# A change to a kernel

A Trainium2 kernel in Tile. Each change is traced through the code before it is run; then its result is given, and at the end why.

## The inputs

From the reference program:

~~~python
D_MODEL = 1024
BATCH = 1
SEQ = 512
DEPTH = 1
GRID_W = 64
CTX_LEN = 256
EPS = 1e-6
N_MOD = 6
SSD_EXPAND = 2
D_SSD = SSD_EXPAND * D_MODEL
SSD_HEADDIM = 64
SSD_HEADS = D_SSD // SSD_HEADDIM
SSD_GROUPS = 4
SSD_HPG = SSD_HEADS // SSD_GROUPS
SSD_STATE = 128
SSD_CONV = 3
SSD_CHUNK = 128
D_BC = SSD_GROUPS * SSD_STATE
D_XBC = D_SSD + 2 * D_BC
DT_MIN = 1e-3
DT_MAX = 1e-1
ATT_HEADS = 16
ATT_KV_HEADS = 4
ATT_GROUP = ATT_HEADS // ATT_KV_HEADS
ATT_HEADDIM = 64
WINDOW = 128
ATT_BLOCK = 128
D_Q = ATT_HEADS * ATT_HEADDIM
D_KV = ATT_KV_HEADS * ATT_HEADDIM
ROPE_BASE = 10000.0
D_FF = 2816
FFN_CONV = 3
N_BRANCH = 2
Z0 = 0
XBC0 = Z0 + D_SSD
DT0 = XBC0 + D_XBC
Q0 = DT0 + 2 * SSD_HEADS
K0 = Q0 + D_Q
V0 = K0 + D_KV
G0 = V0 + D_KV
D_IN = G0 + N_BRANCH * D_MODEL
DEPTH_2 = 4
N_MIXERS = 3
N_SGU_LAYERS = (DEPTH_2 + 2) // 3
N_RWKV_LAYERS = (DEPTH_2 + 1) // 3
N_MLA_LAYERS = DEPTH_2 // 3
RMS_EPS = 1e-6
SGU_WIDTH = 2 * D_MODEL
SGU_CHUNK = 128
SGU_GROUPS = 8
MLA_ROPE = 64
def setup_inputs(seed=0):
    out = dict(first_inputs(seed))
    for name, value in second_inputs(seed + 1).items():
        if name != "x":
            out[name + "_2"] = value
    return out
def setup_inputs(seed=0):
    import zlib
    import numpy as np
    out = dict(_drawn_inputs(seed))
    spreads = {}
    factors = {'ctx': 3.501,
     'b_mod': 4.769,
     'norm1_g': 3.985,
     'norm2_g': 3.273,
     'ssd_conv_b': 8.0,
     'ssd_d': 26.944,
     'ssd_norm_g': 6.044,
     'att_sink': 8.0,
     'ffn_conv_b': 8.0,
     'ctx_2': 4.617,
     'c_ctx_2': 2.815,
     'sgu_gain_2': 8.0,
     'sgu_b_s_2': 8.0,
     'rwkv_w_lora1_2': 4.47,
     'rwkv_w_lora2_2': 4.64,
     'rwkv_a0_2': 8.0,
     'rwkv_k_k_2': 8.0,
     'rwkv_k_a_2': 8.0,
     'rwkv_ln_gain_2': 8.0,
     'rwkv_ln_bias_2': 8.0,
     'mla_q_norm_2': 8.0,
     'mla_kv_norm_2': 8.0,
     'mla_w_uq_2': 3.778,
     'mla_qk_gain_q_2': 8.0,
     'mla_qk_gain_k_2': 8.0}
    for name, (base, spread) in spreads.items():
        noise = np.random.default_rng([zlib.crc32(name.encode()), seed]).standard_normal(out[name].shape)
        drawn = base * np.exp(spread * noise) if base else spread * noise
        out[name] = __import__('jax').numpy.asarray(drawn.astype(out[name].dtype))
    for name, factor in factors.items():
        out[name] = (out[name] * factor).astype(out[name].dtype)
    return out
~~~

## The kernel

This version passes the check below. Parts that the changes do not touch are left out, as marked.

~~~python
from contextlib import ExitStack
from itertools import chain
import numpy as np
import concourse.bass as bass
import concourse.tile as tile
from concourse import mybir
F32 = mybir.dt.float32
F32R = mybir.dt.float32r
BF16 = mybir.dt.bfloat16
AF = mybir.ActivationFunctionType
ALU = mybir.AluOpType
PSUM = bass.MemoryType.PSUM
DRAM = bass.MemoryType.DRAM
AX = mybir.AxisListType
P = 128
D = 1024
L = 512
LC = 256
# ... lines 19 to 25 left out
class Core:
# ... lines 27 to 54 left out
    def nm(self, s):
        self.uid += 1
        return f"{s}_{self.uid}"
# ... lines 58 to 88 left out
    def mod(self, wsrc, bias, conds, outs, mul=1.0, add=0.0, gain=None):
# ... lines 90 to 101 left out
        for acc, out in zip(accs, outs):
# ... lines 103 to 117 left out
            if gain is not None:
                nc.vector.tensor_tensor(out, out, gain, op=ALU.mult)
        yield
    def pump(self, n=1):
        while n > 0 and self.modq:
            try:
                next(self.modq[0][1])
                n -= 1
            except StopIteration:
                self.modq.pop(0)
# ... lines 128 to 130 left out
    def mod_pe(self, pool, wsrc, bias, conds, outs, add=0.0, gain=None):
        nc = self.nc
        pv = [self.pg.tile([P, L], F32, tag="g", name=self.nm("pmv")) for _ in range(2)]
        for k2 in range(0, KD, 2):
# ... lines 135 to 139 left out
            for k in range(2):
                for w in (hi, lo):
                    for j in range(2):
                        nc.tensor.matmul(pv[j][0:4, :], conds[:, k2 + k, :], w[:, k, j * L:(j + 1) * L],
                                         start=k2 + k == 0 and w is hi, stop=k2 + k == KD - 1 and w is lo)
# ... lines 145 to 150 left out
        for c, out in enumerate(outs):
            nc.vector.scalar_tensor_tensor(out, pt[:, :, c], add, bias, op0=ALU.add, op1=ALU.add)
            nc.vector.tensor_tensor(out, pt[:, :, 2 + c], out, op=ALU.add)
            if gain is not None:
                nc.vector.tensor_tensor(out, out, gain, op=ALU.mult)
    def ss_add(self, accs, b, k, pool, scale=1.0, eng=None, tag="t1"):
# ... lines 157 to 162 left out
        if k == KD - 1:
            accs.append(sq)
# ... lines 165 to 193 left out
    def norm_mod(self, blocks, n, s1, sh, pool, tag, keep=None, dst=None, rs=None):
        nc = self.nc
        if rs is None:
            rs = self.rms_rows(blocks, n, D, pool)
        out = []
        for fb in range(KD):
            t = pool.tile([P, n], F32, tag="t2", bufs=2, name=self.nm("nt"))
            nc.vector.scalar_tensor_tensor(t, blocks[fb], s1[:, fb:fb + 1], rs, op0=ALU.mult, op1=ALU.mult)
            if keep is not None:
                nc.scalar.activation(keep[fb], t, AF.Identity, bias=sh[:, fb:fb + 1])
                continue
            if dst is not None:
# ... lines 206 to 211 left out
            out.append((hi, lo))
        return out
    def gemm(self, ps, w, X, f0, n0=0, n=None, fw=P, k0=0, first=True, last=True):
        kt = w[0].shape[1]
        for k in range(kt):
            x = X[k0 + k]
            b = x if n is None else (x[0][:, n0:n0 + n], x[1][:, n0:n0 + n])
            mm = self.mm3(ps, (w[0][:, k, f0:f0 + fw], w[1][:, k, f0:f0 + fw]), b,
                          first and k == 0, last and k == kt - 1)
        return mm
# ... lines 222 to 225 left out
def sgu_values(K, pool, X, nt, wv, fcs, vs, ssq, outer=(), nv=8):
    nc = K.nc
    for fc in fcs:
        wt = [K.w(wv[fc, a], [P, 4, 256]) for a in range(2)]
        vt = pool.tile([P, nt, 256], F32, tag="v", bufs=nv, name=K.nm("v"))
        jobs = [range(nt)] if fc in outer else [(t,) for t in range(nt)]
        for ts in jobs:
# ... lines 233 to 242 left out
        vs.append(vt)
def sgu_rest(K, pool, x, n, X, vs, ssq, wuz, wout, gain, ws, bs, gate, done=None):
    nc = K.nc
    nt = n // P
    F = 2 * D
# ... lines 248 to 253 left out
    S = []
    for fb in range(16):
# ... lines 256 to 280 left out
        S.append((hi, lo))
        if fb % 4 == 3:
            q = fb // 4
            for o in range(4):
                w = K.w(wout[q, o], [P, 4, 256])
                for j in range(2):
                    fo = o * 2 + j
                    po = K.pg.tile([P, n], F32, tag="g", name=K.nm("po"))
                    K.gemm(po, w, S, j * P, k0=q * 4)
# ... lines 290 to 293 left out
T = L + LC
CH = 64
NS = T // CH
class Rwkv:
    def __init__(self, K, ctx, W):
        self.K, self.W, self.c_h = K, W, ExitStack()
        nc, tc = K.nc, K.tc
        self.keep = keep = ctx.enter_context(tc.tile_pool(name="rk", bufs=1, side="right"))
        for n in ("mu", "w0", "a0", "k_k", "k_a", "ln_gain", "ln_bias", "r_k", "bones2", "rmask"):
            t = keep.tile(list(W[n].shape), F32, name="r_" + n)
# ... lines 304 to 313 left out
        K, nc = self.K, self.K.nc
# ... lines 315 to 320 left out
    def run(self, ctx, ctx_shift, XD, xc_in, gates):
        K, W = self.K, self.W
# ... lines 323 to 325 left out
        FE = [[[dp.tile([P, NS, P], F32, name=f"fe{hp}_{d}{j}") for j in range(2)] for d in range(2)] for hp in range(8)]
        TD = [dp.tile([64, NS, 4, CH], F32, name=f"td{hp}") for hp in range(8)]
        RD = [dp.tile([P, T], F32, name=f"rd{hp}") for hp in range(8)]
        ZD = [dp.tile([P, T], F32, name=f"zd{hp}") for hp in range(8)]
        VT = [dp.tile([T, D], F32, name=f"vt{d}") for d in range(2)]
        KN = [[dp.tile([P, T], F32, name=f"{n}{hp}") for n in ("kd", "nk")] for hp in range(8)]
        XVZ = [[dp.tile([P, T + 1], F32, name=f"x{n}{k}") for k in range(KD)] for n in "vz"]
        gam = self.keep.tile([P, 16, NS], F32, name="gam")
        bon = self.keep.tile([P, 8, NS, 2], F32, name="bon")
        with ExitStack() as c1:
            xa = c1.enter_context(tc.tile_pool(name="rxa", bufs=1))
            K.open_w(c1, 2, 3)
            rf = c1.enter_context(tc.tile_pool(name="rf", bufs=1))
# ... lines 339 to 343 left out
            ri = c_i.enter_context(tc.tile_pool(name="ri", bufs=1, side="right"))
            K.pw = c_s.enter_context(tc.tile_pool(name="rpw", bufs=1, space=PSUM, side="right"))
            with ExitStack() as c2:
                K.open_ps(c2, 4, 3)
                K.pool_w = (0, 1, 2)
                rv, rd = (c2.enter_context(tc.tile_pool(name=n, bufs=1)) for n in ("rv", "rd"))
                late = _rwkv_features(K, xa, rf, rv, rd, ri, X, W, lo1, RD, KN, FE, TD, gam, bon, XVZ, ZD, VT)
        K.pool_w = (2,)
        c_o, c_xc = ExitStack(), ExitStack()
        ok = c_o.enter_context(tc.tile_pool(name="rko", bufs=1))
        O = [ok.tile([P, T], F32, name=f"ro{hp}") for hp in range(8)]
        pool = c_s.enter_context(tc.tile_pool(name="rs1", bufs=1))
        late_pool = c_s.enter_context(tc.tile_pool(name="rs2", bufs=1))
        psc = c_s.enter_context(tc.tile_pool(name="rsc", bufs=1, space=PSUM, side="right"))
        with ExitStack() as c2:
            pool0 = c2.enter_context(tc.tile_pool(name="rs0", bufs=1, side="right"))
            psp = c2.enter_context(tc.tile_pool(name="rsp", bufs=1, space=PSUM))
            scan = _rwkv_scan(K, (pool0, pool, late_pool), psc, psp, W, FE, TD, VT, ZD, O, gam, bon, late)
            next(scan)
        c_i.close()
        K.open_w(ctx, 2, 2, side="right")
        keep = c_xc.enter_context(tc.tile_pool(name="xc", bufs=1, side="right"))
# ... lines 366 to 368 left out
        with ExitStack() as c3:
            K.pg = c3.enter_context(tc.tile_pool(name="re", bufs=3, space=PSUM))
            pool = c3.enter_context(tc.tile_pool(name="ro", bufs=1, side="right"))
            parts = (xc, cgate, CT), (None, gate, LT)
            def gemms(fb):
# ... lines 374 to 376 left out
                def steps():
                    jobs = [(0, 0), (0, 1), (1, 0), (1, 1)]
                    if fb == 0:
                        jobs.remove((0, 1))
                        for k in range(KD):
                            for i, j in jobs:
                                mm = part(i, j, (k,))
                            yield mm
                        jobs, pss[1][0] = [(0, 1)], new(0)
                    for i, j in jobs:
                        yield part(i, j, range(KD))
                def part(i, j, ks):
                    w, sl = ws[j], parts[i][2]
                    for k in ks:
                        mm = K.mm3(pss[j][i], (w[0][:, k, :], w[1][:, k, :]), [x[:, sl] for x in X[k]], k == 0, k == KD - 1)
                    return mm
                return pss, steps()
            X = []
            for fb in range(8):
                if fb == 6:
                    pss, steps = gemms(0)
                    for _ in range(6):
                        mm = next(steps)
                    for rest in scan:
                        pass
                    with tc.issue_after(mm.ins):
# ... lines 403 to 407 left out
                X.append(tuple(pool.tile([P, T], F32R, name=K.nm("ox")) for _ in range(2)))
                K.split(*X[fb], O[fb], fb)
# ... lines 410 to 416 left out
            for fb in range(8):
                if fb % 2 == 0:
                    if fb:
                        pss, steps = gemms(fb)
                    for _ in steps:
                        pass
# ... lines 423 to 434 left out
def _rwkv_proj(K, X, wsrc, l0=LC + 1, last=False):
    pc = K.pg.tile([P, LC], F32, tag="g", name=K.nm("pc"))
    pl = K.pg.tile([P, L], F32, tag="g", name=K.nm("pl"))
    for a in range(2):
        w = K.w(wsrc[a], [P, 4, P])
        K.gemm(pc, w, X, 0, 0, LC, k0=4 * a, first=a == 0, last=a == 1)
        mm = K.gemm(pl, w, X, 0, l0, L, k0=4 * a, first=a == 0, last=a == 1)
    return (pc, pl, mm) if last else (pc, pl)
def _rwkv_project(K, ctx, xa, fp, h, xx, ctx_shift, W, KN, XVZ):
# ... lines 444 to 447 left out
    ALL, XC, XL = slice(0, T + 1), slice(0, LC), slice(LC + 1, T + 1)
# ... lines 449 to 466 left out
    def lora(i, fn):
        X = [variant(4 + i, k, pool) for k in range(KD)]
# ... lines 469 to 482 left out
    XK = [variant(1, k, xa, (XL,)) for k in range(KD)]
    lo1 = [[xa.tile([P, T], F32R, name=f"lo{i}{d}") for d in range(2)] for i in range(2)]
    steps = side()
    def chain(hp, k):
        nc.sync.dma_start(KN[hp][0], k)
        sq = temp("th", "sq")
        nc.scalar.activation(sq, k, AF.Square, scale=nkk_v[:, hp:hp + 1])
        ps = K.pm.tile([P, 12], F32, tag="m", name=K.nm("pkk"))
        for t in range(6):
            nc.tensor.matmul(ps[:, 2 * t:2 * t + 2], sq[:, t * P:(t + 1) * P], W["bones2"], start=True, stop=True)
        rs = K.rs_small(ps, 12, 1.0, 1e-12)
        nc.scalar.activation(sq.rearrange("p (c o) -> p c o", o=64), rs.rearrange("p (c o) -> p c o", o=1).to_broadcast([P, 12, 64]), AF.Copy)
        return hp, k, sq
# ... lines 496 to 522 left out
    next(steps)
    K.pool_w = ()
    jobs = []
    for hp in range(NFIRST, 8):
        if ks:
            jobs = [chain(fb, k) for fb, k in enumerate(ks)]
            ks = ()
        pc, pl, mm = _rwkv_proj(K, XK, W["w_in"][1, hp], last=True)
        with tc.issue_after(mm.ins):
            for job in jobs:
                norm(*job)
        k = temp("ak", "k")
        with tc.high_priority():
            nc.scalar.activation(k[:, CT], pc, AF.Copy)
            nc.scalar.activation(k[:, LT], pl, AF.Copy)
            jobs = [chain(hp, k)]
# ... lines 539 to 541 left out
        if hp in (4, 5):
            next(steps)
    XR = [variant(0, k, xa) for k in range(KD)]
    next(steps)
    norm(*jobs[0])
    return XR, lo1
def _rwkv_features(K, xa, fp, rv, rd, ipool, X, W, lo1, RD, KN, FE, TD, gam, bon, XVZ, ZD, VT):
# ... lines 549 to 570 left out
    def inputs(hp):
        out = []
        for n, src in zip(("k", "nkk", "r"), (*KN[hp], RD[hp])):
            out.append(pool.tile([P, T], F32, tag=n, bufs=1 if n == "k" else 2, name=K.nm(n)))
# ... lines 575 to 579 left out
    def copies(o, ps, d=0):
        for sl, p in ps:
            if (sl is CT) == (d == 0):
# ... lines 583 to 591 left out
    def values(fb):
        ps = list(product(2, fb))
        for d in range(2):
            o = out("pvf")
            copies(o, ps, d)
            for q in range(2):
# ... lines 598 to 602 left out
                nc.sync.dma_start(VT[d][q * 384:(q + 1) * 384, fb * P:(fb + 1) * P].rearrange("(t p) f -> p t f", p=P), v)
    def gates(hp):
# ... lines 605 to 608 left out
        nc.sync.dma_start(ZD[hp], o)
    def load(src):
        X.clear()
        for k in range(KD):
# ... lines 613 to 618 left out
            X.append((hi, lo))
    def fill():
        for fn, src in zip((receptance, values, gates), (None, *XVZ)):
            if src:
                load(src)
            for fb in range(8):
                yield fn(fb)
    def direction(hp, d, k, r, nkk, l2):
# ... lines 627 to 641 left out
        B, KK = slice(d * CH, d * CH + CH), slice(CH - d * CH, P - d * CH)
# ... lines 643 to 664 left out
        for q, n in ((0, 8), (8, 4)):
            pM = K.pm.tile([P, n, CH], F32, tag="m", name=K.nm("pM"))
            for c in range(n):
                for h in range(2):
                    rows = slice(h * 64, h * 64 + 64)
                    mm = nc.tensor.matmul(pM[rows, c, :], bk[rows, q + c, B], ra[rows, q + c, 64:128], start=True, stop=True)
# ... lines 671 to 688 left out
        return mt[1], a, (mm, last)
    def bonus(hp, r, aks):
# ... lines 691 to 696 left out
            nc.tensor.matmul(pb[0:64, c, :], kds[:, c * CH:(c + 1) * CH], W["bones2"], start=True, stop=True)
        nc.vector.tensor_copy(bon[64:128, hp], pb[0:64])
    def inverses(hp):
        while done and done[0][0] <= hp:
            p = done.pop(0)[1]
            yield from inverse(p)
    def inverse(p):
        return _rwkv_inverse(K, ipool, mts[p], TL[p], TV[p], tt, TD[p])
    def diagonal(i):
        return _rwkv_diagonal(K, ipool, MD, TL, TV, i)
    mts, done = {}, []
    filler = fill()
    next(filler)
    nxt = inputs(0)
    for hp in range(8):
        k, nkk, r = nxt
        l2 = K.w(W["lora2"][hp], [P, 4, P])
        for d in range(2):
            oth = slice(64 - d * 64, 128 - d * 64)
            nc.gpsimd.memset(l2[1].bitcast(F32)[oth].rearrange("p (i d) f -> p i d f", d=2)[:, :, d, :], 0.0)
        next(filler, None)
        if hp < 7:
            nxt = inputs(hp + 1)
        next(filler, None)
        with K.tc.high_priority(PRIO):
            d0 = direction(hp, 0, k, r, nkk, l2)
        with K.tc.issue_after(d0[2][0].ins), K.tc.issue_after(d0[2][1].ins):
            for _ in inverses(hp):
                pass
        next(filler, None)
        with K.tc.high_priority(PRIO):
            d1 = direction(hp, 1, k, r, nkk, l2)
            mts[hp], aks, _ = zip(d0, d1)
            bonus(hp, r, aks)
        if 0 < hp < 4:
            for _ in diagonal(hp - 1):
# ... lines 733 to 739 stand in the diff
def _rwkv_diagonal(K, pool, MD, TL, TV, i):
    nc = K.nc
    lm = pool.tile([P, 32, 32], F32, tag="lm", bufs=1, name=K.nm("lm"))
    nc.sync.dma_start(lm, MD.rearrange("p b c d h s t -> (p b c d h) s t")[i * P:(i + 1) * P])
    lw = pool.tile([P, 32, 32], F32, tag="lw", bufs=1, name=K.nm("lw"))
    nc.gpsimd.memset(lw, 0.0)
    nc.gpsimd.memset(lw.rearrange("l s t -> l (s t)")[:, ::33], 1.0)
    for u in range(31, 0, -1):
        tm = pool.tile([P, 16, 17], F32, tag="tm", bufs=2, name=K.nm("tm"))
        tv = tm.rearrange("l a b -> l (a b)")[:, 0:u * (32 - u)].rearrange("l (a b) -> l a b", a=u)
# ... lines 750 to 756 stand in the diff
    u0 = i * P
    while u0 < (i + 1) * P:
        hp, u = divmod(u0, 96)
        n = min(96 - u, (i + 1) * P - u0)
        l0 = u0 - i * P
        nc.sync.dma_start(TL[hp][u:u + n], lw[l0:l0 + n])
        if u < 48:
            m = min(48 - u, n)
            nc.scalar.dma_start(TV[hp][u:u + m], lt[l0:l0 + m])
        u0 += n
    yield
def _rwkv_inverse(K, pool, mts, tl, tv, tt, td):
    nc = K.nc
    for b in range(2):
        nc.sync.dma_start(tt[32 * b:32 * b + 32, :, :, 32 * b:32 * b + 32].rearrange("s c u t -> s (c u) t"),
                          tl[48 * b:48 * b + 48].rearrange("u s t -> s u t"))
    v1 = pool.tile([P, NS, 2, 32], F32, tag="v1", bufs=1, name=K.nm("v1"))
# ... lines 774 to 779 stand in the diff
            pq = K.pw.tile([P, 6, 2, 32], F32, tag="w", name=K.nm("pq"))
            for c in range(6):
                for d in range(2):
                    nc.tensor.matmul(pq[32:64, c, d, :], mts[d][rows, q + c, :], v1[rows, q + c, d, :], start=True, stop=True)
            qs = v1[:, 6 * h:6 * h + 6]
            nc.scalar.activation(qs[32:64], pq[32:64], AF.Copy)
            yield
            pw = K.pw.tile([P, 6, 2, 32], F32, tag="w", name=K.nm("pw"))
            for c in range(6):
                for d in range(2):
                    nc.tensor.matmul(pw[0:32, c, d, :], qs[32:64, c, d, :], tt[32:64, q + c, d * 2 + h, 32:64], start=True, stop=True)
            nc.scalar.activation(tt[0:32, q:q + 6, h::2, 32:64], pw[0:32], AF.Copy)
            yield
    nc.sync.dma_start(td, tt)
def _rwkv_scan(K, pools, psum, psp, W, FE, TD, VT, ZD, O, gam, bon, late):
    nc = K.nc
    pool = pools[1]
    mk = W["rmask"].rearrange("p d (o t) -> p d o t", o=1).to_broadcast([P, 2, 2, P])
    ysv, own = {}, {}
    ZR, VR = (slice(0, 64), slice(64, 128)), (slice(64, 128), slice(0, 64))
    HR = ZR
    def operands(n, q):
        if (n % 2, q) not in own:
            pool = pools[n % 2]
            new = lambda n, *shape: pool.tile([P, 4, 2, *shape], F32, name=K.nm(n))
            ar, zv, td, bk = new("ar", 2, P), new("zv", 2, CH), new("td", 2, CH), new("bk", P)
            for h in range(2):
                nc.gpsimd.memset(ar[HR[1 - h], :, :, h, :], 0.0)
            for d in range(2):
                nc.gpsimd.memset(zv[ZR[d], :, d], 0.0)
                nc.gpsimd.memset(td[ZR[d], :, d], 0.0)
            own[n % 2, q] = ar, zv, td, bk
        return own[n % 2, q]
    def prepare(n, q, hp, seg, out):
        st = slice(seg * 4, seg * 4 + 4)
        ar, zv, td, bk = operands(n, q)
        aqs = []
        out[hp, seg] = ar, aqs, zv, td, bk
        kb = pools[n % 2].tile([P, 4, 2, P], F32, tag="kb", bufs=1, name=K.nm("kb"))
        for d in range(2):
            nc.sync.dma_start(kb[:, :, d, :], FE[hp][d][1][:, st])
            for h in range(2):
                nc.sync.dma_start(ar[HR[h], :, d, h, :], FE[hp][d][0][HR[h], st])
        for d in range(2):
            nc.sync.dma_start(td[VR[d], :, d], TD[hp][:, st, 2 * d:2 * d + 2])
            v = VT[d][seg * 256:seg * 256 + 256, hp * P:(hp + 1) * P].rearrange("(i p) f -> p i f", p=CH)
            nc.sync.dma_start(zv[VR[d], :, d].rearrange("p i h v -> p i (h v)"), v)
        yield
        for d in range(2):
            ks = pools[1].tile([P, 4, P], F32, tag="ks", bufs=2, name=K.nm("ks"))
            pb = psp.tile([P, 4, P], F32, tag="pb", name=K.nm("pb"))
            gc = gam[:, hp * 2 + d, seg * 4:seg * 4 + 4].rearrange("p (c o) -> p c o", o=1)
            nc.gpsimd.tensor_tensor(ks, kb[:, :, d, :], gc.to_broadcast([P, 4, P]), op=ALU.mult)
# ... lines 833 to 848 stand in the diff
        c2 = psum.tile([P, 8, CH], F32, tag="c2", bufs=2, name=K.nm("c2"))
        px, pS, pz, py = c1[:, 0:2], c1[:, 2:4], (c2[:, 0:2], c1[:, 4:6]), c2[:, 2:4]
        for h in range(2):
            for d in range(2):
                nc.tensor.matmul(px[VR[d], h, :], aq[:, d, h, 64:128], zv[:, i, d, h, :], start=True, stop=False)
            for d in range(2):
# ... lines 855 to 865 stand in the diff
        S2 = pool.tile([P, 2, CH], F32, tag="S", bufs=4, name=K.nm("S"))
# ... lines 867 to 892 stand in the diff
            if i == 0:
                tiles[q] = tiles.pop((hp, seg))
                if seg == 0:
                    states[q] = pool.tile([P, 2, CH], F32, tag="S", bufs=4, name=K.nm("S"))
                    nc.gpsimd.memset(states[q], 0.0)
# ... lines 898 to 929 stand in the diff
    m = 2 * sum(r[-1] for r in runs)
    yv = pool.tile([P, m, CH], F32, tag="y", bufs=2, name=K.nm("y"))
    z = pool.tile([P, m * 32], F32, tag="oz", bufs=2, name=K.nm("oz"))
    y3, vo = yv[R], yv[V]
    y = y3.rearrange("p (i h) v -> p i h v", h=2)
    mn, va, rs = (K.sm.tile([P, 8], F32, tag=n, name=K.nm(n))[R, 0:m] for n in ("mn", "va", "vr"))
    def bc(ap):
        return ap.rearrange("p (a o) -> p a o", o=1).to_broadcast([64, m, CH])
    j, at = 0, []
    for y0, y1, c, i, n in runs:
        ts, js = slice((c + i) * CH, (c + i + n) * CH), slice(j, j + n)
        at.append((ts, slice(j * CH, (j + n) * CH), slice(c + i, c + i + n), slice(2 * j, 2 * (j + n))))
        nc.sync.dma_start(vo[:, 2 * j:2 * (j + n)].rearrange("p (i h) v -> p i (h v)", h=2),
                          VT[0][ts, hp * P:(hp + 1) * P].rearrange("(i p) f -> p i f", p=CH))
        nc.sync.dma_start(z[:, at[-1][1]], ZD[hp][:, ts])
        nc.scalar.activation(y[:, js], y1[V, ::-1][:, i:i + n], AF.Copy)
        nc.vector.tensor_tensor(y[:, js], y0[R, i:i + n], y[:, js], op=ALU.add)
        j += n
    nc.vector.reduce_sum(mn, y3, axis=AX.X)
    nc.vector.tensor_scalar(mn, mn, 1.0 / CH, None, op0=ALU.mult)
    eng.tensor_tensor(y3, y3, bc(mn), op=ALU.subtract)
    sq = pool.tile([P, m, CH], F32, tag="ysq", bufs=1, name=K.nm("ysq"))
    nc.scalar.activation(sq[R], y3, AF.Square)
    nc.vector.reduce_sum(va, sq[R], axis=AX.X)
    nc.vector.tensor_scalar(va, va, 1.0 / CH, 64e-5, op0=ALU.mult, op1=ALU.add)
    nc.gpsimd.tensor_tensor(rs, va, K.mhalf[R, :m], op=ALU.pow)
    eng.tensor_tensor(y3, y3, bc(rs), op=ALU.mult)
# ... lines 957 to 962 stand in the diff
    b = pool.tile([P, m * 32], F32, tag="ob", bufs=2, name=K.nm("ob"))
    b3 = b.rearrange("p (i t) -> p i t", t=CH)
    nc.scalar.activation(b3, pt[:, :, 1], AF.Identity, bias=W["ln_bias"][:, hp:hp + 1])
    nc.vector.scalar_tensor_tensor(b3, pt[:, :, 0], W["ln_gain"][:, hp:hp + 1], b3, op0=ALU.mult, op1=ALU.add)
    for ts, js, _, _ in at:
        eng.tensor_tensor(O[hp][:, ts], b[:, js], z[:, js], op=ALU.mult)
NGATES = 12
def mla(K, x, xc, rows, c_xc, mods, W):
    nc, tc = K.nc, K.tc
    (scl, scc), (shl, shc), (gate,) = mods
    dp = K.dram
    ZD = [dp.tile([P, L], F32, name=f"mz{h}") for h in range(16)]
    OD = [dp.tile([P, L], F32, name=f"mo{h}") for h in range(16)]
    with ExitStack() as cx:
        keep = cx.enter_context(tc.tile_pool(name="mk", bufs=1))
        kr = [keep.tile([P, T], F32R, name=f"kr{n}") for n in "hab"]
        for hh in range(2):
            nc.gpsimd.memset(kr[1 + hh][64 - hh * 64:128 - hh * 64].bitcast(F32), 0.0)
        ssr = keep.tile([P, 6], F32, name="ssr")
        c_in = ExitStack()
        def rope(pool, dst_f, src):
            sw = pool.tile([P, L], F32, tag="sw", bufs=1, name=K.nm("sw"))
            for r0 in (0, 64):
                nc.scalar.activation(sw[r0:r0 + 32], src[r0 + 32:r0 + 64], AF.Copy)
                nc.scalar.activation(sw[r0 + 32:r0 + 64], src[r0:r0 + 32], AF.Copy)
            nc.gpsimd.tensor_tensor(sw, sw, sinT, op=ALU.mult)
            nc.vector.tensor_tensor(dst_f, src, cosT, op=ALU.mult)
            nc.vector.tensor_tensor(dst_f, dst_f, sw, op=ALU.add)
        with ExitStack() as c1:
            K.open_ps(c1)
            c_a, c_z, made, vpool = ExitStack(), ExitStack(), {}, []
            pool = c_a.enter_context(tc.tile_pool(name="ma", bufs=1))
            XC = K.norm_mod(xc, LC, scc, shc, pool, "c", rs=K.rows(rows[0], 2))
            c_xc.close()
            inp = c_in.enter_context(tc.tile_pool(name="mi", bufs=1, side="right"))
            kvn = [(inp.tile([P, T], F32R, name=f"kvh{i}"), inp.tile([P, T], F32R, name=f"kvl{i}")) for i in range(2)]
            cqn = [(inp.tile([P, L], F32R, name=f"cqh{i}"), inp.tile([P, L], F32R, name=f"cql{i}")) for i in range(6)]
# ... lines 1000 to 1005 left out
            XL = [tuple(zp.tile([P, L], F32R, name=f"xl{i}{k}") for i in range(2)) for k in range(KD)]
# ... lines 1007 to 1015 left out
            for X, sl in ((XC, CT), (XL, LT)):
                ps = [K.pg.tile([P, sl.stop - sl.start], F32, tag="g", name=K.nm("pkv")) for _ in ws]
                for _ in zip(*(K.gemm_steps(p, w, X) for p, w in zip(ps, ws))):
                    pass
# ... lines 1020 to 1050 left out
            def gates(hs):
                for h in hs:
# ... lines 1053 to 1058 left out
                    nc.scalar.dma_start(ZD[h], z)
# ... lines 1060 to 1065 left out
            for h in range(NGATES, 16):
                if h >= 12:
                    next(make)
                gates((h,))
            c_z.close()
        if True:
            K.open_ps(c2, 2, 1)
            pool = c2.enter_context(tc.tile_pool(name="mv", bufs=1))
            vpool.append(pool)
            psum = c2.enter_context(tc.tile_pool(name="mhp", bufs=1, space=PSUM))
            last = iter(())
            for h in range(16):
                while h not in made:
                    next(make)
                Ps = []
                ops = made.pop(h)
                if h == 15:
                    c_in.close()
                    po = c_in.enter_context(tc.tile_pool(name="mo", bufs=1, side="right"))
                    OD[14:] = [tuple(po.tile([P, L], F32R, name=f"oe{i}{j}") for j in range(2)) for i in range(2)]
                    first = mla_out(K, po, OD[:8], W["w_out"], 0, x, gate)
                for _ in _mla_scores(K, pool, psum, h, ops, kr, Ps):
                    next(last, None)
                    if h + 1 not in made:
                        next(make, None)
                    next(last, None)
                for _ in last:
                    pass
                if h == 15:
                    for _ in first:
                        pass
                last = _mla_values(K, pool, psum, h, ops, Ps, ZD, OD)
            for _ in last:
                pass
# ... lines 1100 to 1109 left out
def mla_out(K, pool, src, wdram, a, x, gate):
    nc = K.nc
    X = []
    for i, s in enumerate(src):
# ... lines 1114 to 1118 left out
        X.append(s)
# ... lines 1120 to 1124 left out
def _mla_heads(K, pool, vpool, tmp, W, cqn, kvn, ssr, rope, made):
    nc = K.nc
    SC = 192.0 ** -0.5
    for hp in range(8):
# ... lines 1129 to 1139 left out
        for q, n in ((qp, "qp"), (qrf, "qr")):
            S = [pool.tile([P, L], F32R, tag=f"{n}{hh}", bufs=2, name=K.nm(n)) for hh in range(2)]
            for hh in range(2):
                rows, oth = slice(hh * 64, hh * 64 + 64), slice(64 - hh * 64, 128 - hh * 64)
                nc.scalar.activation(S[hh][rows], q[rows], AF.Copy)
                nc.vector.tensor_tensor(S[hh][oth], q[rows], S[hh][rows].bitcast(F32), op=ALU.subtract)
            QR.append(S)
# ... lines 1147 to 1209 left out
def _mla_scores(K, pool, psum, h, operands, kr, Ps):
    nc = K.nc
    qnx, qp, qr, knx, vx, rqs, rqn, rkb = operands
    for t in range(4):
# ... lines 1214 to 1230 left out
        Ps.append(sc)
        yield
def _mla_values(K, pool, psum, h, operands, Ps, ZD, OD):
# ... lines 1234 to 1236 left out
    nc.sync.dma_start(z, ZD[h])
# ... lines 1238 to 1256 left out
def attention(K, XL, XC, W, GD, AD, steps):
    nc, tc = K.nc, K.tc
    with ExitStack() as cx:
        pool = cx.enter_context(tc.tile_pool(name="at", bufs=1))
# ... lines 1261 to 1314 left out
        def fill():
            def queries(blk):
                w = K.w(W["w_q"][blk], [P, KD, P])
                pl = K.pg.tile([P, L], F32, tag="g", name=K.nm("pl"))
                yield from K.gemm_steps(pl, w, XL)
                q = rope(pl)
                S = []
                for hh in range(2):
                    rows, oth = slice(hh * 64, hh * 64 + 64), slice(64 - hh * 64, 128 - hh * 64)
                    s = pool.tile([P, L], F32R, tag=f"q{hh}", bufs=3, name=K.nm("qs"))
                    nc.scalar.activation(s[rows], q[rows], AF.Copy)
                    nc.vector.tensor_tensor(s[oth], q[rows], s[rows].bitcast(F32), op=ALU.subtract)
                    S.append(s)
                made[blk] = S
            def gates(i):
                w = K.w(W["w_g"][i], [P, KD, P])
                pl = K.pg.tile([P, L], F32, tag="g", name=K.nm("pl"))
                yield from K.gemm_steps(pl, w, XL)
                g = pool.tile([P, L], F32, tag="gt", bufs=1, name=K.nm("gt"))
                nc.scalar.activation(g, pl, AF.Tanh, scale=0.5)
                nc.gpsimd.tensor_scalar(g, g, 1.0, None, op0=ALU.add)
                nc.sync.dma_start(GD[i], g)
            yield from queries(0)
            yield from queries(1)
            for blk in range(8):
                yield from gates(2 * blk)
                yield from gates(2 * blk + 1)
                if blk < 6:
                    yield from queries(blk + 2)
        def scores(blk, hh, Ps, nbs, rds):
# ... lines 1345 to 1347 left out
            for t in range(4):
# ... lines 1349 to 1369 left out
                Ps.append(pr)
                yield
        def values(blk, hh, Ps, nbs, rds):
# ... lines 1373 to 1375 left out
            def product(kt, c0, n, ph, pl):
                jobs = [(po[:, c0:c0 + n], v[:, kt, kv, :], ph), (po[0:64, c0:c0 + n], v[:, kt, kv, 0:64], pl)]
                for j, (o, a, b) in enumerate(jobs[::-1] if kt == 1 else jobs):
# ... lines 1379 to 1383 left out
            todo = None
            for kt in (0, 2, 3, 4, 5, 1):
# ... lines 1386 to 1396 left out
                if todo:
                    product(*todo)
                todo = (kt, ts[0] * P, n, ph, pl)
                yield
            product(*todo)
# ... lines 1402 to 1410 left out
        def first(gen, n=400):
            while True:
                with tc.high_priority(n):
                    try:
                        next(gen)
# ... lines 1416 to 1419 left out
        filler = fill()
        last = iter(())
        side = steps(lambda shape, name: pool.tile(shape, F32, name=name))
        while 1 not in made:
            next(filler)
        with tc.manual_schedule(engines={mybir.EngineType.PE}):
            for blk in range(8):
                for hh in range(2):
# ... lines 1428 to 1430 left out
                    for t, _ in enumerate(first(scores(blk, hh, Ps, nbs, rds))):
                        next(filler, None)
                        next(last, None)
                        next(filler, None)
                        next(last, None)
                        next(side if (2 * blk + hh) % 2 or t == 3 else filler, None)
                        if t < 2:
                            next(filler, None)
                    for _ in last:
                        pass
                    last = first(values(blk, hh, Ps, nbs, rds))
            for _ in filler:
                next(last, None)
            for _ in side:
                next(last, None)
            for _ in last:
                pass
def ssd_steps(K, XL, XC, W, keep, tmp, S):
# ... lines 1449 to 1467 left out
    S.update(cw=cw, cb=cb, ng=ng, db=db, mk=mk, dtT=dtT, dd=dd, laT=laT, ex=ex, wd=wd)
# ... lines 1469 to 1524 left out
def ssd(K, XL, XC, W, V, YD, ssy, last):
    nc, tc = K.nc, K.tc
    with ExitStack() as cx:
# ... lines 1528 to 1531 left out
        for _ in _ssd_project(K, pool, XL, XC, W, V, 0, cur):
            pass
        for g in range(4):
            nxt, zs = {}, []
            fill = _chain(_ssd_gate(K, pool, XL, W, g, zs), _ssd_project(K, pool, XL, XC, W, V, g + 1, nxt) if g < 3 else last)
            y = pool.tile([P, 4, L], F32, tag="y", bufs=1, name=K.nm("y"))
            for _ in _ssd_scan(K, pool, psum, V, g, cur, y):
                next(fill, None)
            for _ in fill:
                pass
# ... lines 1542 to 1546 left out
def _ssd_project(K, pool, XL, XC, W, V, g, out):
# ... lines 1548 to 1564 left out
    for j in range(6):
        fb = (g * 4 + j) if j < 4 else (16 + g if j == 4 else 20 + g)
        w = K.w(W["w_xbc"][fb], [P, KD, P])
        for X, n, nt in ((XC, LC, 2), (XL, L, 4)):
            if j == 5 and X is XC:
# ... lines 1570 to 1576 left out
            s = BF if (j == 4 and X is XL) else u
# ... lines 1578 to 1581 left out
            if j == 4:
                dst = BTc if X is XC else BTl
            else:
                dst = (xTc if X is XC else xTl)[:, :, j * P:(j + 1) * P]
            nc.scalar.activation(dst, pt, AF.Copy)
        yield
def _ssd_gate(K, pool, XL, W, g, zs):
    nc = K.nc
    for j in range(4):
# ... lines 1591 to 1596 left out
        zs.append(z)
        yield
def _ssd_scan(K, pool, psum, V, g, A, y):
# ... lines 1600 to 1607 left out
    def states(t, d, S):
# ... lines 1609 to 1613 left out
        S2 = pool.tile([P, 8, CH], F32, tag=f"S{d}", bufs=2, name=K.nm("S"))
        if S is None:
            nc.scalar.activation(S2, p, AF.Copy)
        else:
            nc.gpsimd.tensor_tensor(S2, S, bc(ex[:, t, 128 + o:136 + o]), op=ALU.mult)
            nc.vector.tensor_tensor(S2, S2, p, op=ALU.add)
        return S2
    def off(t, d, S):
        o = d * 32 + g * 8
        p = psum.tile([P, 8, CH], F32, tag="s", name=K.nm("pof"))
        nc.tensor.matmul(p, CF[:, (t - 2) * P:(t - 1) * P], S, start=True, stop=True)
# ... lines 1625 to 1627 left out
    Sf = states(1, 0, states(0, 0, None))
    Sb = states(0, 1, states(1, 1, None))
    yield
    for c in range(4):
# ... lines 1632 to 1638 left out
        nc.vector.tensor_tensor_reduce(junk, cbs, K.ident, 1.0, 0.0, ALU.mult, ALU.add, accum_out=cbd)
# ... lines 1640 to 1670 left out
        if c < 3:
            Sf = states(t, 0, Sf)
    for c in range(3, -1, -1):
# ... lines 1674 to 1677 left out
        if c > 0:
            Sb = states(t, 1, Sb)
# ... lines 1680 to 1697 left out
class Mixer:
    def __init__(self, K, W, YD, AD, GD, ssy):
        self.K, self.W, self.YD, self.AD, self.GD, self.ssy, self.cx = K, W, YD, AD, GD, ssy, ExitStack()
    def load(self, pool, srcs):
        K = self.K
        X = []
        for i, s in enumerate(srcs):
            o = pool.tile([P, L], F32, tag="oin", bufs=2, name=K.nm("oin"))
            K.nc.sync.dma_start(o, s)
            X.append(self.pair(pool, i))
# ... lines 1708 to 1713 left out
        K = self.K
        K.pump_every = 1
# ... lines 1716 to 1719 left out
    def att(self, fb):
        K, nc = self.K, self.K.nc
# ... lines 1722 to 1726 left out
        self.MA.append(ga)
    def run(self, x, gate):
        K, W, MA = self.K, self.W, self.MA
# ... lines 1730 to 1738 left out
        for fb in range(NEARLY_ATT, 8):
            for _ in self.att(fb):
                pass
        M = []
        for fb in range(8):
# ... lines 1744 to 1746 left out
            py = K.pg.tile([P, L], F32, tag="g", name=K.nm("py"))
            for a in range(2):
                K.gemm(py, K.w(W["w_o_ssd"][fb, a], [P, KD, P]), XY, 0, k0=a * KD, first=a == 0, last=a == 1)
            nc.vector.tensor_tensor(gs, py, gs, op=ALU.mult)
            nc.gpsimd.tensor_tensor(gs, MA[fb], gs, op=ALU.add)
            M.append(self.pair(self.pool, fb))
            K.split(*M[fb], gs, fb)
        acc = [pool.tile([P, L], F32, tag="gs", bufs=2, name="mss")]
        K.pump_from = K.n_w + 8
# ... lines 1756 to 1764 left out
def ffn(K, x, r, s1, sh, gate, g, W, side):
    nc, tc = K.nc, K.tc
    with ExitStack() as cx:
# ... lines 1768 to 1774 left out
        X = K.norm_mod(x, L, s1, sh, pool, "f", rs=K.rows(r, 4))
        for half in range(2):
            S = []
            for j in range(11):
# ... lines 1779 to 1781 left out
                if half == j == 0:
                    for _ in zip(*[K.gemm_steps(p, w, X) for p, w in zip(ps, ws)]):
                        pass
# ... lines 1785 to 1788 left out
                for ab, (p, fb) in enumerate(zip(ps, fbs)):
# ... lines 1790 to 1793 left out
                    us.append(u)
# ... lines 1795 to 1801 left out
                S.append((hi, lo))
# ... lines 1803 to 1805 left out
            for fb in range(8):
                p = K.pg.tile([P, L], F32, tag="g", name=K.nm("pd"))
                K.gemm(p, K.w(W["w_down"][half, fb, :, 0:6, :], [P, 6, P]), S, 0, k0=0, first=True, last=False)
                mm = K.gemm(p, K.w(W["w_down"][half, fb, :, 6:11, :], [P, 5, P]), S, 0, k0=6, first=False, last=True)
# ... lines 1810 to 1821 left out
    return rf, f, mm
# ... lines 1823 to 1830 left out
def layout(i):
# ... lines 1832 to 1873 left out
    o["R_lora1"] = np.stack([split_cols(np.concatenate(list(rw(n)), 1), 4, P)[0] for n in ("w_lora1", "a_lora1")])
# ... lines 1875 to 1905 left out
def network(ctx, tc, A, out):
    nc = tc.nc
    K = Core(ctx, tc, A)
# ... lines 1909 to 1920 left out
    NG = vp.tile([P, 3, KD], F32, name="ngs")
    nc.sync.dma_start(NG, A["ng"])
    V = {}
    def add(j, key, conds, **kw):
        V[key] = [vp.tile([P, KD], F32, name=f"v_{key}_{n}") for n in range(len(conds))]
        K.modq.append((key, K.mod(A["mw"][j], MB[:, j], conds, V[key], **kw)))
# ... lines 1927 to 1950 left out
    with ExitStack() as c1:
        K.open_w(c1, 2, 3)
        K.mp = mod_stack.enter_context(tc.tile_pool(name="mp", bufs=1, side="right"))
        c_x = ExitStack()
        xx = c_x.enter_context(tc.tile_pool(name="bx", bufs=1, side="right"))
        XC = [tuple(xx.tile([P, LC], F32R, name=f"xc{h}{k}") for h in "hl") for k in range(8)]
        XL = [tuple(xx.tile([P, L], F32R, name=f"xl{h}{k}") for h in "hl") for k in range(8)]
# ... lines 1958 to 1976 left out
        def steps(tmp):
            return ssd_steps(K, XL, XC, sub("S"), sk, tmp, VS)
# ... lines 1979 to 1982 left out
        with ExitStack() as c2:
# ... lines 1984 to 1986 left out
            ssd(K, XL, XC, sub("S"), VS, YD, ssy, M.attention_part(c_x))
# ... lines 1988 to 1991 left out
    K.pump_every = 1
# ... lines 1993 to 1997 left out
    XC = [tuple(cp.tile([P, LC], F32R, name=f"cx{h}{k}") for h in "hl") for k in range(KD)]
    def ctx_norm(pool):
        xs = []
        for k in range(KD):
            xs.append(pool.tile([P, LC], F32, tag="xci", bufs=8, name=K.nm("xci")))
# ... lines 2003 to 2006 left out
    with ExitStack() as c1:
        K.open_ps(c1)
        K.need("gt2")
        K.pool_w = (0, 2)
        rf, f, mm = ffn(K, x, r, V["sc2"][0], V["sh2"][0], V["gt2"][0], NG[:, 2], sub("F"), ctx_norm)
        K.need("gt_3")
    mod_stack.close()
    K.pool_w = (2,)
# ... lines 2015 to 2022 left out
    W = sub("G0")
# ... lines 2024 to 2028 left out
    with ExitStack() as c1:
        K.open_ps(c1)
        pool = c1.enter_context(tc.tile_pool(name="sg00", bufs=1))
        with tc.issue_after(mm.ins):
            sgu_values(K, cp, XC, 2, W["wv"], range(1), vc, ssc, nv=NEARLY)
        rs = K.rows(f, 4)
        with tc.issue_after(K.last_row.ins):
            sgu_values(K, cp, XC, 2, W["wv"], range(1, NEARLY), vc, ssc, nv=NEARLY)
        X = K.norm_mod(x, L, sg, V["sh_0"][0], pool, "X", rs=rs)
        prf = K.rows(rf, 4)
        with tc.issue_after(K.last_lo.ins):
# ... lines 2040 to 2072 left out
    with ExitStack() as c1:
        W = sub("L")
        wp = c1.enter_context(tc.tile_pool(name="lv", bufs=1))
        for n in ("q_norm", "kv_norm", "gqn", "gkn", "gqr", "gkr"):
            t = wp.tile(list(W[n].shape), F32, name="l_" + n)
# ... lines 2078 to 2080 left out
    W = sub("G1")
    with ExitStack() as c1:
# ... lines 2083 to 2085 left out
        X = K.norm_mod(x, L, V["sc_3"][0], V["sh_3"][0], pool, "X", rs=K.rows(row, 4))
# ... lines 2087 to 2104 left out
~~~

## The check

Each version is built for the chip and then run in the instruction-level simulator with its race detector on. The run must end, and the outputs must be finite and agree with the reference within bounds. A version can fail by a data race, a semaphore race, a deadlock, NaN or inf, wrong values, a read of memory that it has not written, or a refusal by the build. The simulator fills memory that was never written with NaN and refuses most reads of bytes that still belong to an earlier tile. Tile gives a tile its slot at its first write; tiles of one tag take their slots in the order in which the code first writes them, while other ready work may be reordered; a deadlock over slots is found when the kernel is built.

## Change 1, to the kernel above

~~~diff
--- before.py
+++ after.py
@@ -733,7 +733,7 @@
                 pass
             done.extend((hp + LAG, p) for p in ((hp - 1,) if hp < 3 else (hp - 1, hp)))
     c_f.close()
-    return chain(diagonal(3), diagonal(4), inverse(4), inverse(5), diagonal(5), (None,) * 2, inverse(6), inverse(7))
+    return chain(diagonal(3), diagonal(4), (None,) * 2, inverse(4), inverse(5), diagonal(5), (None,) * 4, inverse(6), inverse(7))
 NTEMP = 4
 PRIO = 70
 LAG = 1
@@ -750,7 +750,7 @@
         nc.vector.tensor_tensor(tv, lm[:, 0:u, u:u + 1].to_broadcast([P, u, 32 - u]),
                                 lw[:, u:u + 1, u:32].to_broadcast([P, u, 32 - u]), op=ALU.mult)
         nc.vector.tensor_tensor(lw[:, 0:u, u:32], lw[:, 0:u, u:32], tv, op=ALU.add)
-        if u % 4 == 0:
+        if u % 8 == 0:
             yield
     lt = lm
     nc.scalar.activation(lt.rearrange("l t s -> l s t"), lw, AF.Copy)
@@ -774,6 +774,8 @@
     for h in range(2):
         nc.sync.dma_start(v1[h * 64:h * 64 + 32].rearrange("t c d s -> t (c d) s"),
                           tv.rearrange("(c h) t s -> h t c s", h=2)[h])
+    yield
+    yield
     for q in (0, 6):
         for h in range(2):
             rows = slice(h * 64, h * 64 + 32)
@@ -833,16 +835,16 @@
             for i in range(4):
                 nc.tensor.transpose(pb[:, i, :], ks[:, i, :], K.ident)
             nc.scalar.activation(bk[:, :, d, :], pb, AF.Copy)
-        yield
+            yield
         for i in range(4):
             pgm = psp.tile([P, 2, 2, P], F32, tag="pgm", bufs=2, name=K.nm("pgm"))
             for d in range(2):
                 nc.tensor.matmul(pgm[:, d], kb[:, i, d, :], ar[:, i, d], start=True, stop=True)
             aqs.append(pool.tile([P, 2, 2, P], F32, tag="aq", bufs=10, name=K.nm("aq")))
             nc.vector.tensor_tensor(aqs[i], pgm, mk, op=ALU.mult)
-            if i % 2:
-                yield
-    def chunk(hp, seg, i, tiles, S, y):
+            yield
+    def chunk(hp, seg, i, tiles, states, q, y):
+        S = states[q]
         ar, aqs, zv, td, bk = tiles
         aq = aqs[i]
         c1 = psum.tile([P, 8, CH], F32, tag="c1", bufs=2, name=K.nm("c1"))
@@ -855,11 +857,13 @@
                 nc.tensor.matmul(px[VR[d], h, :], ar[:, i, d, h, 64:128], S[:, d, :], start=False, stop=True)
         x = pool.tile([P, 2, CH], F32, tag="xs", bufs=2, name=K.nm("xs"))
         nc.scalar.activation(x, px, AF.Copy)
+        yield
         for h in range(2):
             for d in range(2):
                 nc.tensor.matmul(pz[d][ZR[d], h, :], td[:, i, d, h, :], x[:, h, :], start=True, stop=True)
         nc.scalar.activation(zv[ZR[0], i, 0], pz[0][ZR[0]], AF.Copy)
         nc.vector.tensor_copy(zv[ZR[1], i, 1], pz[1][ZR[1]])
+        yield
         for d in range(2):
             for h in range(2):
                 nc.tensor.matmul(pS[HR[h], d, :], bk[:, i, d, h * 64:h * 64 + 64], zv[:, i, d, h, :], start=True, stop=True)
@@ -867,26 +871,25 @@
         for d in range(2):
             gc = gam[:, hp * 2 + d, seg * 4 + i:seg * 4 + i + 1]
             nc.vector.scalar_tensor_tensor(S2[:, d, :], S[:, d, :], gc, pS[:, d, :], op0=ALU.mult, op1=ALU.add)
+        states[q] = S2
+        yield
         for h in range(2):
             for d in range(2):
                 nc.tensor.matmul(py[ZR[d], h, :], ar[:, i, d, h, 0:64], S[:, d, :], start=True, stop=False)
             for d in range(2):
-                mm = nc.tensor.matmul(py[ZR[d], h, :], aq[:, d, h, 0:64], zv[:, i, d, h, :], start=False, stop=True)
+                nc.tensor.matmul(py[ZR[d], h, :], aq[:, d, h, 0:64], zv[:, i, d, h, :], start=False, stop=True)
         if i % 2:
             nc.vector.tensor_copy(y[:, i], py)
         else:
             nc.scalar.activation(y[:, i], py, AF.Copy)
-        return mm, S2
-    outs, tiles, ys, states, ahead = [], {}, {}, {}, [iter(()), iter(())]
-    todo = [[(hp, seg) for hp in range(q, 8, 2) for seg in range(3)] for q in range(2)]
-    for q in range(2):
-        for _ in prepare(0, q, *todo[q][0], tiles):
-            pass
-    for step in range(4 * 12 + 2):
-        if step == 46:
-            yield
+        yield
+    def advance(gen):
+        with K.tc.high_priority():
+            next(gen, None)
+    def step(s, ahead):
+        gens, jobs = [], []
         for q in range(2):
-            n, i = divmod(step - 2 * q, 4)
+            n, i = divmod(s - 2 * q, 4)
             if not 0 <= n < 12:
                 continue
             hp, seg = todo[q][n]
@@ -898,32 +901,68 @@
                 ys[q] = pool.tile([P, 4, 2, CH], F32, tag="ys", bufs=6, name=K.nm("ys"))
                 if n < 11:
                     ahead[q] = prepare(n + 1, q, *todo[q][n + 1], tiles)
-            with K.tc.high_priority():
-                mm, states[q] = chunk(hp, seg, i, tiles[q], states[q], ys[q])
-            if step:
-                with K.tc.issue_after(mm.ins):
-                    next(late, None)
-            next(ahead[q], None)
-            if outs and q:
-                outs.pop(0)()
+                    next(ahead[q])
             y = ys[q]
-            jobs = []
+            gens.append(chunk(hp, seg, i, tiles[q], states, q, y))
             if n == 11 and i == 2:
-                jobs = [[(ysv[hp], y, 4, 1, 3)], [(y, ysv[hp], 8, 0, 3)]]
+                jobs += [(hp, [(ysv[hp], y, 4, 1, 3)]), (hp, [(y, ysv[hp], 8, 0, 3)])]
             if i == 3:
-                for _ in ahead[q]:
-                    pass
                 if seg == 0:
-                    jobs = [[(y, y, 0, 0, 4)]]
+                    jobs.append((hp, [(y, y, 0, 0, 4)]))
                 elif seg == 1:
                     ysv[hp] = y
                 elif n == 11:
-                    jobs = [[(ysv[hp], y, 4, 0, 1), (y, ysv[hp], 8, 3, 1)]]
+                    jobs.append((hp, [(ysv[hp], y, 4, 0, 1), (y, ysv[hp], 8, 3, 1)]))
                 else:
-                    jobs = [[(ysv[hp], y, 4, 0, 4)], [(y, ysv[hp], 8, 0, 4)]]
-            for runs in jobs:
-                outs.append(lambda a=(hp, runs): _rwkv_out(K, pools[2], W, *a, VT, ZD, O, bon, nc.vector if n == 11 else nc.gpsimd))
-    yield outs
+                    jobs += [(hp, [(ysv[hp], y, 4, 0, 4)]), (hp, [(y, ysv[hp], 8, 0, 4)])]
+        def fill(q):
+            if (s - 2 * q) % 4:
+                next(ahead[q], None)
+        a, b = gens[0], gens[-1]
+        advance(a)
+        fill(0)
+        if a is not b:
+            advance(b)
+        fill(1)
+        advance(a)
+        next(late, None)
+        if a is not b:
+            advance(b)
+        fill(0)
+        advance(a)
+        fill(1)
+        advance(a)
+        next(late, None)
+        if a is not b:
+            advance(b)
+            advance(b)
+        if ends and ends[0][0] <= s:
+            next(ends.pop(0)[1], None)
+        outs.extend(jobs)
+    def output(job):
+        hp, runs = job
+        return _rwkv_out(K, pools[2], W, hp, runs, VT, ZD, O, bon, nc.vector if hp in (todo[0][-1][0], todo[1][-1][0]) and runs[0][2] else nc.gpsimd)
+    outs, ends, tiles, ys, states, ahead = [], [], {}, {}, {}, [iter(()), iter(())]
+    todo = [[(hp, seg) for hp in range(q, 8, 2) for seg in range(3)] for q in range(2)]
+    for q in range(2):
+        for _ in prepare(0, q, *todo[q][0], tiles):
+            pass
+    with K.tc.manual_schedule(engines={mybir.EngineType.PE}):
+        for s in range(46):
+            step(s, ahead)
+            if outs and len(ends) < 2:
+                ends.append((s + 3, output(outs.pop(0))))
+                next(ends[-1][1])
+        for _, gen in ends:
+            next(gen, None)
+        ends.clear()
+    yield
+    for s in range(46, 50):
+        step(s, ahead)
+        if outs:
+            for _ in output(outs.pop(0)):
+                pass
+    yield [lambda job=job: list(output(job)) for job in outs]
 def _rwkv_out(K, pool, W, hp, runs, VT, ZD, O, bon, eng):
     nc = K.nc
     R, V = slice(0, 64), slice(64, 128)
@@ -957,6 +996,7 @@
     for _, _, cs, ms in at:
         b2 = bon[V, hp, cs].rearrange("p c (h o) -> p (c h) o", o=1)
         nc.gpsimd.tensor_tensor(vo[:, ms], vo[:, ms], b2.to_broadcast([64, b2.shape[1], CH]), op=ALU.mult)
+    yield
     pt = K.pw.tile([P, m // 2, 2, CH], F32, tag="w", name=K.nm("pt"))
     for i in range(m // 2):
         nc.tensor.transpose(pt[:, i].rearrange("p a t -> p (a t)"), yv[:, 2 * i:2 * i + 2].rearrange("p h v -> p (h v)"), K.ident)
~~~

### Trace

1. The diff, hunk by hunk.
 - `late` chain: the pads are now `(None,) * 2` and `(None,) * 4`.
 - `_rwkv_diagonal`: yields at `u % 8 == 0`, formerly at `u % 4 == 0`.
 - `_rwkv_inverse`: two extra yields after the loads of `tt` and `v1`.
 - `prepare`: the yield moves inside the `d` loop, and there is a yield after every `i`. Tags `kb`, `ks`, `pb`, `pgm`, `aq`.
 - `chunk`: becomes a generator with four yields; it writes `states[q]` itself. Tags `c1`, `c2`, `xs`, `S`.
 - The driver: `step`, `advance`, `fill`, `output`; 46 steps inside `tc.manual_schedule(engines={PE})`, then a yield, four more steps, and the remaining jobs.
 - `_rwkv_out`: a yield before `pt`. Tags `y`, `oz`, `ob`, `w`.

2. Does `late` write TD before `prepare` loads it, and end before `c_i.close()`? A diagonal gives yields at u = 24, 16, 8 plus the last: 4. An inverse gives 2 + 8 = 10, its `td` DMA being issued on the following call. Numbered calls: diagonals 1-8, pads 9-10, inverse 4 on 11-20 with its DMA on call 21; inverse 5 DMA on 31; diagonal 5 on 31-34; pads 35-38; inverse 6 DMA on 49; inverse 7 DMA on 59. `step` makes two calls, so these fall in steps 10, 15, 24 and 29. The loads of TD[4], TD[5], TD[6], TD[7] are issued in steps 20, 22, 32 and 34. All writes come earlier in code, and 59 is below 92.

3. Do all four stages of `chunk` run in each step? `a` is advanced four times; `b` once, once and twice more, also four. Its yields are after `x`, after `zv`, after `states[q] = S2`, and after the `y` copy. Each chunk is therefore complete when its step ends, and `S` in stage four is still the local old state.

4. Does `prepare` finish before its tiles are used? It has 1 + 2 + 4 = 7 yields. The first is taken by `next(ahead[q])` at i = 0; `fill(q)` runs twice in each of i = 1, 2, 3. Six fills do d=0, d=1, then i=0..3. `aqs[3]` is appended by the end of the step with i = 3, so no index error arises.

5. Slots of `S`, `ys`, `aq`. `S`: old and new per q gives 4 of 4, each old one last read in stage four before the next step's write. `aq`: at q0 i=2 there are 2 old + 2 new, plus 4 of q1: 8. At q0 i=3 there are 1 + 4 plus 3: 8. Both are under 10. `ys`: near step 12 the live tiles are 3 for q0 and 2 for q1, under 6. `c1`, `c2`, `xs` each hold one per q, and their earlier readers precede the next step's writes.

6. `_rwkv_out` split in two: `y` and `oz` have two slots, and `len(ends) < 2` lets two outputs be open; step s+3 pops one before a third begins. `mn`, `va`, `rs` are not read after the new yield. The one slot of `w` has its readers in the same segment as its writes. That closes.

7. PSUM scratch of `prepare`: `pb` is written by the transposes and read by the copy before the yield; each `pgm` likewise is read by the `mk` multiply before its yield. `ks` also dies in its own segment. No slot is held across a yield.

8. `kb` is held across yields. It is made by `pools[n % 2].tile([P, 4, 2, P], F32, tag="kb", bufs=1, ...)`, one slot per parity shared by q0 and q1. Its readers are `ks` for both d, and the last is `nc.tensor.matmul(pgm[:, d], kb[:, i, d, :], ...)` at i = 3. Do the lives for q0 and q1 overlap?
 - s=0: q0 at i=0 runs `prepare(1, 0)`: kb(q0) in `pools[1]`, DMAs issued.
 - s=1: fills of q0: d=0, d=1.
 - s=2: q0 fills do i=0 and i=1 of `pgm`. q1 has n=0, i=0 and runs `prepare(1, 1)`: kb(q1), same pool, same tag. Its DMA must wait for kb(q0)'s slot.
 - s=3: q0 i=3, q1 i=1. Calls in order: `advance(a)`, `fill(0)` = q0 `pgm` 2, `advance(b)`, `fill(1)` = q1 d=0, `advance(a)`, `late`, `advance(b)`, `fill(0)` = q0 `pgm` 3, and so on.

9. Is a late slot alone fatal? A DMA waiting for a slot can simply be scheduled later while other work proceeds. In the old code, at step 3 q0's one `next(ahead[0])` did `pgm` 2 and 3 before q1's `next(ahead[1])` did its transposes, and PE was not held to code order anyway.

10. Now PE is under `manual_schedule(engines={PE})`, read as holding PE to the written order. In that order q1's d=0 transposes `nc.tensor.transpose(pb[:, i, :], ks[:, i, :], K.ident)` precede q0's `pgm` 3 matmuls. The transposes need `ks`, which gpsimd computes from `kb[:, :, d, :]` of q1. That kb needs its DMA, which needs the single slot. The slot is released only when q0's `pgm` 3 matmuls have read kb(q0), and these stand behind the transposes on PE. The cycle is closed: transposes → `ks` → kb(q1) DMA → release of kb(q0) → `pgm` 3 → transposes.

11. Can another parity or slot break it? Both are `prepare(1, ...)`, so both take `pools[1]`; `bufs=1` is printed in an unchanged line. Raised priority in `advance` covers only `chunk`, not `fill`. The first `prepare(0, q)` pair runs one after the other and is harmless. The same interleaving would recur every four steps.

12. The tail: steps 46-49 have n = 11 for each q that still runs, use parity 1 only and call no unfinished `prepare`, so closing `rs0` and `rsp` is safe. `ends` is drained before the yield. Nothing there comes earlier than step 3.

13. Weighing: everything else closes. The `kb` slot cycle is met at s=3, on every schedule if PE keeps the written order, and would be found while building. The one uncertainty is how strictly `manual_schedule` fixes PE order. The forecast is a deadlock over the `kb` slot.

Verdict before the run: it deadlocks (chance of passing: 9 in 100).

### Result

The version deadlocked.

~~~text
DeadlockException: Deadlock detected!
Tile kb_4704_24339 (needed by I-24340, InstDMACopy from kernel.py::822) is waiting for a slot of tag 'kb' of pool 'rs1' (bufs=1); all of that tag's slots are held by kb_4652_24128.
Tile kb_4810_24853 (needed by I-24854, InstDMACopy from kernel.py::822) is waiting for a slot of tag 'kb' of pool 'rs0' (bufs=1); all of that tag's slots are held by kb_4773_24645.
Tile y_4914_25568 (needed by I-25573, InstDMACopy from kernel.py::981) is waiting for a slot of tag 'y' of pool 'rs2' (bufs=2); all of that tag's slots are held by y_4766_24625, y_4803_24833.
Tile oz_4915_25569 (needed by I-25574, InstDMACopy from kernel.py::983) is waiting for a slot of tag 'oz' of pool 'rs2' (bufs=2); all of that tag's slots are held by oz_4767_24626, oz_4804_24834.
Tile v1_4891_25400 (needed by I-25401, InstDMACopy from kernel.py::775) is waiting for a slot of tag 'v1' of pool 'ri' (bufs=1); all of that tag's slots are held by v1_4796_24779.
If the tiles on a line above must be live at the same time, raise bufs= for their tag or give some of them another tag.
  line 2139, in kernel: with tile.TileContext(nc, schedule_with_timeline_sim=True) as tc:
~~~

## Why change 1 failed

Another version passed the same check. Against the failing version:

~~~diff
--- before.py
+++ after.py
@@ -817,7 +817,7 @@
         ar, zv, td, bk = operands(n, q)
         aqs = []
         out[hp, seg] = ar, aqs, zv, td, bk
-        kb = pools[n % 2].tile([P, 4, 2, P], F32, tag="kb", bufs=1, name=K.nm("kb"))
+        kb = pool.tile([P, 4, 2, P], F32, tag="kb", bufs=2, name=K.nm("kb"))
         for d in range(2):
             nc.sync.dma_start(kb[:, :, d, :], FE[hp][d][1][:, st])
             for h in range(2):
~~~

`kb` has one slot per parity: `pools[n % 2].tile(... tag="kb", bufs=1 ...)`. At s=2 q1 calls `prepare(1, 1)` while q0's `prepare(1, 0)` still has all its `pgm` matmuls to write; 2 and 3 are left when s=2 ends. At s=3 the code runs `fill(0)` (q0 `pgm` 2), then `fill(1)` (q1, d=0 transposes), then `fill(0)` (q0 `pgm` 3). Under `manual_schedule(engines={PE})`, q1's transposes stand ahead of `pgm` 3. They need `ks`, made from q1's `kb`, whose DMA waits for the slot that q0's `kb` keeps until `pgm` 3 has read it: a cycle.

The message shows it: `kb_4704_24339` of `rs1` waits, held by `kb_4652_24128` (likely this pair). `rs0`, `v1`, `y` and `oz` are likely stuck behind the same PE order.

The rule is from the code and the message: a one-slot tag cannot serve two lives that a fixed engine order interleaves.

The kernel before the change also had `bufs=1`, but it wrote q0's `pgm` 2 and 3 before q1's transposes, and its scan did not open `manual_schedule`.

The repair, `pool.tile(... bufs=2 ...)`, gives q0 and q1 a slot each in one pool. The next `kb` after these two comes at s=4, after q0's `pgm` 3, so it is a cure.

On a chip. The build stops while the instructions are being ordered, so no program exists and nothing reaches a chip.

The trace in hindsight. The forecast was right, and for the right cause. Step 8 decided it by running `fill` by hand at s=2 and s=3; step 10 closed the cycle. The recounts hold: seven yields in `prepare`, four in `chunk`, calls 21, 31, 49 and 59 of `late` in steps 10, 15, 24 and 29, and eight live `aq` tiles against ten. Step 10 rested on a reading of `manual_schedule` as strict PE order; the deadlock supports it. The `y` and `oz` waits do not refute step 6, since the PE transposes that read `y`, and whose results the last reader of `oz` needs, likely stand behind the blocked ones. The trace named no second fault.

To carry over. When a change splits generators finer and fixes an engine's order with `manual_schedule`, list every tile held across a yield, with its pool and `bufs`, and check that the last reader of the old tile is written before the first instruction on that engine that needs the next one.
